# A change to a kernel

A Trainium2 kernel in raw Bass. Each change is traced through the code before it is run; then its result is given, and at the end why.

## The inputs

From the reference program:

~~~python
D_MODEL = 1024
BATCH = 1
SEQ = 128
DEPTH = 2
DEC_BATCH = 1
DEC_SEQ = 128
PAST_LEN = 128
GRID_W = 64
GLA_HEADS = 4
GLA_DK = 64
GLA_DV = 128
GLA_KEY = GLA_HEADS * GLA_DK
GLA_VAL = GLA_HEADS * GLA_DV
GLA_GATE_RANK = 16
GLA_GATE_NORM = 16.0
GLA_CHUNK = 64
CONV_CH = 256
CONV_WIDTH = 31
NA_HEADS = 4
NA_HD = 64
NA_DIM = NA_HEADS * NA_HD
NA_WIN_ROWS = 8
NA_WIN_COLS = 16
NA_QBLOCK = 16
NA_KBLOCK = NA_QBLOCK + NA_WIN_COLS
MIX_WIDTH = GLA_VAL + CONV_CH + NA_DIM
IN_SPLITS = (GLA_KEY, GLA_KEY, GLA_VAL, GLA_VAL, 2 * GLA_GATE_RANK, 2 * CONV_CH, NA_DIM, NA_DIM, NA_DIM)
IN_WIDTH = 2 * GLA_KEY + 2 * GLA_VAL + 2 * GLA_GATE_RANK + 2 * CONV_CH + 3 * NA_DIM
N_EXPERTS = 64
TOP_K = 8
N_GROUPS = 8
TOPK_GROUPS = 4
EXPERT_DIM = 256
SHARED_DIM = 256
ROUTED_SCALE = 2.5
MOE_BLOCK = 128
EPS = 1e-6
kernel_name = 'hybrid_gla_conv_natten_moe_diffusion_step'
~~~

The reference program's inputs, by name, type and shape:

~~~text
x_prompt: float32 [1, 128, 1024]
x_sample: float32 [1, 128, 1024]
state_gla: float32 [1, 2, 2, 4, 64, 128]
cache_na_k: float32 [1, 2, 4, 128, 64]
cache_na_v: float32 [1, 2, 4, 128, 64]
c: float32 [1, 1024]
c_ctx: float32 [1024]
w_ada: float32 [2, 1024, 6144]
b_ada: float32 [2, 6144]
norm_mix: float32 [2, 1024]
norm_ffn: float32 [2, 1024]
w_in: float32 [2, 1024, 2848]
gla_w_gate: float32 [2, 2, 16, 256]
gla_b_gate: float32 [2, 2, 256]
gla_out_norm: float32 [2, 128]
conv_dw: float32 [2, 31, 256]
conv_dw_b: float32 [2, 256]
conv_ln_g: float32 [2, 256]
conv_ln_b: float32 [2, 256]
conv_pw: float32 [2, 256, 256]
na_q_norm: float32 [2, 64]
na_k_norm: float32 [2, 64]
na_rpb: float32 [2, 4, 15, 31]
w_out: float32 [2, 1024, 1024]
router_w: float32 [2, 1024, 64]
router_bias: float32 [2, 64]
exp_w_gate: float32 [2, 64, 1024, 256]
exp_w_up: float32 [2, 64, 1024, 256]
exp_w_down: float32 [2, 64, 256, 1024]
sh_w_gate: float32 [2, 1024, 256]
sh_w_up: float32 [2, 1024, 256]
sh_w_down: float32 [2, 256, 1024]
~~~

## The kernel

This version passes the check below. Parts that the changes do not touch are left out, as marked.

~~~python
import concourse.bass as bass
from concourse import mybir
F32 = mybir.dt.float32
BF16 = mybir.dt.bfloat16
ALU = mybir.AluOpType
ACT = mybir.ActivationFunctionType
AX = mybir.AxisListType
P = 128
D = 1024
KT = D // P
DEPTH = 2
STREAMS = 2
HEADS = 4
DK = 64
DV = 128
PAIRS = HEADS // 2
RANK = 16
CONV_CH = 256
TAPS = 31
HALO = TAPS // 2
GRID_W = 64
WIN_ROWS = 8
WIN_COLS = 16
RPB_COLS = 2 * WIN_COLS - 1
RPB_HEAD = (2 * WIN_ROWS - 1) * RPB_COLS
IN_WIDTH = 2848
EXPERTS = 64
GROUPS = 8
PER_GROUP = EXPERTS // GROUPS
TOP_K = 8
TOP_GROUPS = 4
FF = 256
ROUTED_SCALE = 2.5
EPS = 1e-6
LEVELS = 7
NEVER = -1e30
SLOTS = 4
SLOT = 3 * KT * FF
ADA_CHUNKS = 12
ADA_FIRST = 4
IN_CHUNKS = [(1536, 544), (0, 512), (512, 512), (2080, 768), (1024, 512)]
OUT_CHUNKS = 2
PRE_SLOTS = 3
C_ADA = len(IN_CHUNKS)
C_OUT = C_ADA + ADA_CHUNKS
C_SH = C_OUT + OUT_CHUNKS
PRE = C_SH + 1
ADA_LATER = ADA_CHUNKS - ADA_FIRST
ADA_EARLY = 5
ADA_GLA = 9
UNITS_IN = [(0, 0, 2 * RANK, True, None)] + [(0, 2 * RANK + P * j, P, True, None) for j in range(4)]
UNITS_IN += [(1, P * j, P, True, None) for j in range(4)]
UNITS_IN += [(2, 0, 512, False, st) for st in range(STREAMS)]
UNITS_IN += [(3, c0, w, False, st) for st in range(STREAMS) for c0, w in ((0, 512), (512, 256))]
UNITS_IN += [(4, 0, 512, False, st) for st in range(STREAMS)]
LAST_UNIT = [max(u for u, unit in enumerate(UNITS_IN) if unit[0] == c) for c in range(len(IN_CHUNKS))]
PROJ_BANKS = (2, 3, 6, 7)
STORES = 4
TILE = 32
WIDTHS = [(4,), (1, 1, 1, 1), (2, 2), (3, 1), (2, 2), (1, 1, 1, 1), (3, 1), (2, 2), (2, 2), (1, 1, 1, 1),
          (3, 1), (2, 2), (2, 2), (1, 1, 1, 1), (3, 1), (2, 2), (2, 2), (3, 1), (1, 1, 1, 1), (2, 2), (3, 1),
          (2, 1, 1), (2, 2), (3, 1), (2, 2), (1, 1, 1, 1)]
PASSES = len(WIDTHS)
WIDE = [sum(ws.count(w) for ws in WIDTHS) for w in range(5)]
def placed():
    at = {w: sum(WIDE[w + 1:]) for w in range(1, 5)}
    experts = []
    for ws in WIDTHS:
        first = 0
        experts.append([])
        for w in ws:
            experts[-1].append((at[w], first, w))
            at[w] += 1
            first += w
    return experts
PLACED = placed()
LOADED = [(p, r) for p, experts in enumerate(PLACED) for r, first, w in experts]
EXPERT_PASS = [p for p, r in LOADED]
assert sorted(r for p, r in LOADED) == list(range(EXPERTS)) and all(sum(ws) == P // TILE for ws in WIDTHS)
LEFT_ROUNDS = 2
R_DW, R_DWB, R_LNG, R_LNB, R_ON, R_QN, R_KN, R_END = 0, 31, 32, 33, 34, 35, 36, 37
SIGNALS = """x_loaded c_loaded const_set const_step matrices c_sig c_step first_in0 first_in1
first_in2 first_in3 first_done first_kept first_bias bias_next small_in vec_in norm_in attn_in shared_in chunk_in0 chunk_in1 chunk_in2
gate_in0 gate_in1 gate_in2 gate_in3 down_in0 down_in1 down_in2 down_in3 act_step dve_step ada_done ada_kept bias_in square_done var_ready
root_ready mod_shown h_ready hT_shown hT_ready vec_shown vec_ready proj_done proj_kept z_shown la_log la_ready
conv_sig tap conv_ready convT_shown ctok_ready convB_shown conv_neg cact_ready pw_shown cat_conv nq_ready
kco_ready nT_shown nT_ready bias_ready scores_shown max_ready p_exp p_ready pT_shown pT_ready pv_shown cat_na
gg_sig decay_shown E_ready X_ready pair_shown masked att_ready o_shown go_ready goT_shown cat_gla st_pre
st_exp kd_ready st_shown st_kept mix_shown x_mid logits_shown scored g2_shown g2_kept stored y_out hs1 hs2 hs3 ordered tables_shown
tables_kept sorted_shown order_ready
rest1 rest2 chosen_ready counted places sh_gu sh_silu sh_act sh_turned sh_kept sh_done G_ready
S_ready X_shown X_kept gu_done silu_done act_done turned turn_kept Y_shown Y_kept scattered left_in left_base left_hot left_G left_Xs
left_Xk left_gu left_silu left_act left_turned left_kept left_Ys left_Yk left_done""".split()
def rpb_window(rpb, layer, head, half):
    flat = rpb.rearrange("l h r c -> l (h r c)")
    first = head * RPB_HEAD + (WIN_ROWS - 2 + half) * RPB_COLS + (WIN_COLS - 1) - (GRID_W - 1)
    row = flat[layer, first:first + 1]
    ap = [list(d) for d in row.ap]
    return bass.AP(row.tensor, row.offset, [[1, GRID_W], [RPB_COLS, 2], [1, GRID_W]])
def expert_slot(e):
    return (e + 2) % SLOTS
def build(nc, A):
    def sb(name, shape, dt=F32):
        return nc.alloc_sbuf_tensor(name, shape, dt)
    s = {name: nc.alloc_semaphore(name) for name in SIGNALS}
    ring = sb("ring", [P, SLOTS, SLOT])
    x = sb("x", [P, STREAMS, D])
    ada = sb("ada", [P, ADA_CHUNKS, P])
    h = sb("h", [P, STREAMS, D])
    gbc = sb("gbc", [P, D])
    hT = sb("hT", [P, KT, STREAMS * P])
    mid = sb("mid", [P, 5120])
    qT = mid[:, 0:512].rearrange("p (a n) -> p a n", a=PAIRS)
    kT = mid[:, 512:1024].rearrange("p (a n) -> p a n", a=PAIRS)
    v = mid[:, 1024:2048].rearrange("p (s n) -> p s n", s=STREAMS)
    gg = mid[:, 2048:3072].rearrange("p (s n) -> p s n", s=STREAMS)
    la = mid[:, 3072:4096].rearrange("p (s a n) -> p s a n", s=STREAMS, a=2)
    ci = mid[:, 4096:5120].rearrange("p (a n) -> p a n", a=4)
    lrT = sb("lrT", [33, STREAMS * P])
    nax = sb("nax", [P, STREAMS, 3 * HEADS * DK])
    cat = sb("cat", [P, KT, STREAMS * P])
    sm = sb("sm", [P, 256])
    ident = sb("ident", [P, P])
    flip = sb("flip", [P, P])
    pick = sb("pick", [P, 4, STREAMS, P])
    mf = sb("mf", [P, LEVELS + 1, P])
    mb = sb("mb", [P, LEVELS + 1, P])
    suf = sb("suf", [P, 2, P])
    maskf = sb("maskf", [P, LEVELS + 1, P], BF16)
    maskb = sb("maskb", [P, LEVELS, P], BF16)
    maskr = sb("maskr", [P, P])
    tri8 = sb("tri8", [P, GROUPS, GROUPS])
    zero = sb("zero", [P, P])
    cs = sb("cs", [P, KT, 32])
    craw = sb("craw", [P, 3, 2, KT])
    vec = sb("vec", [R_END, CONV_CH])
    vecT = sb("vecT", [P, 2, R_END])
    wg = sb("wg", [33, 2 * HEADS * DK])
    s0 = sb("s0", [P, 2, HEADS, DV])
    gk = sb("gk", [P, DK])
    wpw = sb("wpw", [P, 2, CONV_CH])
    wr = sb("wr", [P, KT, EXPERTS])
    rbias = sb("rbias", [P, EXPERTS])
    hpad = sb("hpad", [P, 2, STREAMS, P + 2 * HALO])
    gate = sb("gate", [P, STREAMS, EXPERTS])
    ones = sb("ones", [P, P])
    wanted = sb("wanted", [P, LEFT_ROUNDS * P])
    caps = sb("caps", [P, EXPERTS])
    expert_no = sb("expert_no", [P, EXPERTS])
    class Scratch:
        def __init__(self, base):
            self.base, self.at = base, 0
        def take(self, n):
            self.at += n
            return self.base[:, self.at - n:self.at]
# ... lines 156 to 174 left out
    E = h[:, :, :].rearrange("p s (l n) -> p s l n", n=P)
    X = hT[:, :, :].rearrange("p k n -> p (k n)").rearrange("p (b l n) -> p b l n", b=2, n=P)
# ... lines 177 to 188 left out
    Y = hTf[:, 0:D]
    tmf = tm[:].rearrange("p l n -> p (l n)")
    G = [tmf[:, 128 * b:128 * (b + 1)].bitcast(BF16).rearrange("p (s n) -> p s n", s=STREAMS)
         for b in range(2)]
    S = tmf[:, 384:640].rearrange("p (s n) -> p s n", s=STREAMS)
# ... lines 194 to 196 left out
    biased = naf[:, 128:256].rearrange("p (s n) -> p s n", s=2)
    chosen = naf[:, 256:384].rearrange("p (s n) -> p s n", s=2)
    top = naf[:, 384:512].rearrange("p (s g n) -> p s g n", s=2, n=8)
    ties = naf[:, 1092:1220].rearrange("p (s g n) -> p s g n", s=2, n=8)
    beats = naf[:, 1220:1348].rearrange("p (s g n) -> p s g n", s=2, n=8)
    grp = naf[:, 640:656].rearrange("p (s g) -> p s g", s=2)
    place = naf[:, 700:828].rearrange("p (s e) -> p s e", s=2)
    load = naf[0:EXPERTS, 836:900]
    left_i = naf[0:EXPERTS, 900:964].bitcast(mybir.dt.int32)
    any_left = naf[0:EXPERTS, 692:693]
    any_left_i = naf[0:EXPERTS, 693:694].bitcast(mybir.dt.int32)
    own_load = naf[0:EXPERTS, 1092:1156]
    own_key = naf[0:EXPERTS, 1156:1220]
    keys = naf[0:EXPERTS, 1220:1284]
    order = naf[0:EXPERTS, 1284:1348]
    order_i = naf[0:EXPERTS, 1348:1412].bitcast(mybir.dt.int32)
    load_rank = naf[0:EXPERTS, 1412:1413]
    sel = naf[:, 964:1092].rearrange("p (s e) -> p s e", s=2)
    rank, best = (naf[:, at:at + 16].rearrange("p (s n) -> p s n", s=2) for at in (656, 672))
    tot = naf[:, 688:690]
    ps = nc.alloc_psum_tensor("ps", [P, 8, 512], F32)
    def bank(b, lo=0, hi=512):
        return ps[:, b, lo:hi]
    const_steps = [0]
    def step(ins):
        const_steps[0] += 1
        ins.then_inc(s["const_step"], 1)
    def steps_done(eng):
        eng.wait_ge(s["const_step"], const_steps[0])
    def keep(view, cond, fill, base, pattern, mult):
        step(nc.gpsimd.affine_select(out=view, in_=view, compare_op=cond, fill=fill, base=base,
                                     pattern=pattern, channel_multiplier=mult))
    def number(view, pattern, base=0, mult=0):
        step(nc.gpsimd.iota(view, pattern, base=base, channel_multiplier=mult,
                            allow_small_or_imprecise_dtypes=True))
    def halves(lv):
        w = P >> (lv + 1)
        return ([t[:, lv, :].rearrange("p (b a r) -> p b a r", a=2, r=w)[:, :, a, :]
                 for t in (mf, mb, maskf, maskb)] for a in range(2))
    def ada_product(w, out):
        for kt in range(KT):
            for c in range(4):
                last = nc.tensor.matmul(out[32 * c:32 * (c + 1), :], cs[:, kt, :], w[:, kt, P * c:P * (c + 1)],
                                        start=(kt == 0), stop=(kt == KT - 1))
        return last
    def ada_weights(slot):
        return ring[:, slot, 0:KT * 512].rearrange("p (k n) -> p k n", k=KT)
    def ada_columns(which, n):
        return A["w_ada"][which, :, 512 * n:512 * (n + 1)].rearrange("(p k) n -> p k n", k=KT)
    def load_bias(eng, which, lo, hi, sem):
        for c in range(4):
            eng.dma_start(ada[32 * c + 2:32 * c + 3, lo:hi, :],
                          A["b_ada"][bass.ds(which, 1), :].rearrange("l (n c m) -> l n c m", c=4, m=P)[:, lo:hi, c, :])\
               .then_inc(sem, 16)
    CONSTANTS = ((cs, 0.0), (ident, 0.0), (flip, 0.0), (pick, 0.0), (mf, 1.0), (mb, 1.0), (suf, 1.0), (maskf, 1.0),
                 (maskb, 1.0), (maskr, 0.0), (tri8, 1.0), (zero, 0.0), (s0, 0.0), (wg, 0.0), (lrT, 1.0), (hpad, 0.0),
                 (ones, 1.0)) + tuple(
                     (caps[:, sum(WIDE[w + 1:]):sum(WIDE[w:])], float(TILE * w)) for w in range(1, 5))
    first_in = [s["first_in0"], s["first_in1"], s["first_in2"], s["first_in3"]]
    with nc.Block() as block:
        @block.gpsimd
        def _(pool):
            number(wanted[:], [[1, LEFT_ROUNDS * P]])
            number(expert_no[:], [[0, EXPERTS]], mult=1)
            pool.wait_ge(s["const_set"], len(CONSTANTS))
            keep(ident[:], ALU.not_equal, 1.0, 0, [[-1, P]], 1)
            keep(flip[:], ALU.not_equal, 1.0, -(P - 1), [[1, P]], 1)
            for c in range(4):
                for st in range(STREAMS):
                    keep(pick[:, c, st, :], ALU.not_equal, 1.0, -(32 * c + st), [[0, P]], 1)
            keep(mf[:, LEVELS, :], ALU.is_ge, 0.0, 0, [[1, P]], -1)
            keep(mb[:, LEVELS, :], ALU.is_ge, 0.0, 0, [[-1, P]], 1)
            keep(suf[:, 0, :], ALU.is_ge, 0.0, -1, [[-1, P]], 1)
            keep(suf[:, 1, :], ALU.is_ge, 0.0, -1, [[1, P]], -1)
            step(nc.gpsimd.memset(maskf[:, LEVELS, :], 0.0))
            rows = [maskr[64 * half:64 * half + 64, :].rearrange("p (r k) -> p r k", k=GRID_W) for half in range(2)]
            for half in range(2):
                steps_done(pool)
                keep(rows[half][:, :, 0:48], ALU.is_ge, NEVER, -(GRID_W - 1 - 8), [[0, 2], [1, 48]], 1)
            steps_done(pool)
            keep(tri8[:], ALU.is_ge, 0.0, -1, [[1, GROUPS], [-1, GROUPS]], 0)
            steps_done(pool)
            for c in range(4):
                for st in range(STREAMS):
                    keep(pick[:, c, st, :], ALU.not_equal, 1.0, -(32 * c + 2), [[0, P]], 1)
            keep(maskf[:, LEVELS, :], ALU.not_equal, 2.0, 0, [[-1, P]], 1)
            for half in range(2):
                steps_done(pool)
                keep(rows[half][:, :, 16:64], ALU.is_ge, NEVER, GRID_W - 1 + 7 - 16, [[0, 2], [-1, 48]], -1)
            steps_done(pool)
        @block.sync
        def _(sp):
            sp.dma_start(craw[:, 0, 0, :], A["c_ctx"].rearrange("(p k) -> p k", k=KT)).then_inc(s["c_loaded"], 16)
            sp.dma_start(craw[:, 0, 1, :], A["c"][0].rearrange("(p k) -> p k", k=KT)).then_inc(s["c_loaded"], 16)
            for n in range(ADA_FIRST):
                sp.dma_start(ada_weights(n), ada_columns(0, n)).then_inc(first_in[n], 16)
            for st, name in ((0, "x_prompt"), (1, "x_sample")):
                sp.dma_start(x[:, st, :], A[name][0]).then_inc(s["x_loaded"], 16)
            sp.wait_ge(s["x_loaded"], 32)
        @block.tensor
        def _(pe):
            pe.wait_ge(s["c_step"], 1)
            for n in range(ADA_FIRST):
                pe.wait_ge(first_in[n], 16)
                ada_product(ada_weights(n), ps[:, n, 0:P]).then_inc(s["first_done"], 1)
        @block.scalar
        def _(act):
            act.wait_ge(s["c_loaded"], 32)
            nc.scalar.activation(craw[:, 1], craw[:, 0], ACT.Sigmoid).then_inc(s["c_sig"], 1)
            for n in range(ADA_FIRST):
                act.wait_ge(s["first_done"], n + 1)
                nc.scalar.copy(ada[:, n, :], ps[:, n, 0:P]).then_inc(s["first_kept"], 1)
            act.wait_ge(s["first_kept"], ADA_FIRST)
            load_bias(act, 0, 0, ADA_FIRST, s["first_bias"])
            act.wait_ge(s["first_bias"], 64)
        @block.vector
        def _(dve):
            for t, val in CONSTANTS:
                nc.vector.memset(t[:], val).then_inc(s["const_set"], 1)
            dve.wait_ge(s["c_sig"], 1)
            dve.wait_ge(s["const_set"], 1)
            nc.vector.tensor_tensor(cs[:, :, 0:2].rearrange("p k s -> p s k"), craw[:, 0], craw[:, 1],
                                    ALU.mult).then_inc(s["c_step"], 1)
    def dma_in(eng, out, in_, sem):
        eng.dma_start(out, in_).then_inc(sem, 16)
    def pre_slot(n):
        return n % PRE_SLOTS
    def pre_loaded(eng, n):
        eng.wait_ge(chunk_in[pre_slot(n)], 16 * (n // PRE_SLOTS + 1))
    def load_gate_up(eng, slot, weights, sem):
        for j, w in enumerate(weights):
            dma_in(eng, slot[:, KT * FF * j:KT * FF * (j + 1)].rearrange("p (k n) -> p k n", k=KT),
                   w.rearrange("(p k) n -> p k n", k=KT), sem)
    def load_down(eng, slot, w, sem):
        dma_in(eng, slot[:, 2 * KT * FF:SLOT].rearrange("p (j n) -> p j n", j=2),
               w.rearrange("(p j) n -> p j n", j=2), sem)
    def gate_up(slot, k):
        return slot[:, 0:2 * KT * FF].rearrange("p (a k n) -> p a k n", a=2, k=KT)[:, :, k, :]
    def down(slot, j, half):
        return slot[:, 2 * KT * FF:SLOT].rearrange("p (j n) -> p j n", j=2)[:, j, 512 * half:512 * (half + 1)]
    def chunk_used(eng, n):
        if n < C_ADA:
            eng.wait_ge(s["proj_done"], LAST_UNIT[n] + 1)
        elif n < C_OUT:
            eng.wait_ge(s["ada_done"], n - C_ADA + 1)
        elif n < C_SH:
            eng.wait_ge(s["mix_shown"], 2 * (n - C_OUT + 1))
        else:
            eng.wait_ge(s["sh_done"], STREAMS)
# ... lines 346 to 348 left out
    N_SMALL, N_VEC, N_ATTN = 18, 8, 2 * HEADS + 2
# ... lines 350 to 352 left out
    with nc.Block() as block:
# ... lines 354 to 411 left out
            def gate_up_free(k):
                slot = expert_slot(k)
                if k >= SLOTS:
                    sp.wait_ge(s["gu_done"], EXPERT_PASS[k - SLOTS] + 1)
                elif slot < PRE_SLOTS:
                    chunk_used(sp, max(n for n in range(PRE) if pre_slot(n) == slot))
                else:
                    sp.wait_ge(s["st_kept"], 1)
                    sp.wait_ge(s["go_ready"], STREAMS)
                    sp.wait_ge(s["stored"], 16 * STORES * (layer + 1))
# ... lines 422 to 436 left out
        def rsqrt_dve(dve, link, k, ss, v, r0, t, r, scale):
            nc.vector.tensor_scalar(v, ss, scale, EPS, ALU.mult, ALU.add).then_inc(s["var_ready"], 1)
            dve.wait_ge(s["root_ready"], k + 1)
            link(nc.vector.tensor_tensor(t, r0, r0, ALU.mult))
            link(nc.vector.tensor_tensor(t, t, v, ALU.mult))
            link(nc.vector.tensor_scalar(t, t, -0.5, 1.5, ALU.mult, ALU.add))
            link(nc.vector.tensor_tensor(r, r0, t, ALU.mult))
        def rsqrt_act(act, link, k, v, r0):
            act.wait_ge(s["var_ready"], k + 1)
            link(nc.scalar.activation(r0, v, ACT.Ln))
            nc.scalar.activation(r0, r0, ACT.Exp, scale=-0.5).then_inc(s["root_ready"], 1)
        def numbers(k, part):
            at, n = ((0, 2), (20, 16), (10, 2), (100, 4), (120, 4), (140, 2))[k]
            return sm[:, at + n * part:at + n * (part + 1)]
        N_IN, N_QK, N_CONV, N_GLA, N_FFN = 0, 1, 2, 3, 5
# ... lines 452 to 470 left out
        def ada_bank(m):
            return bank(m % 2 if m < ADA_EARLY else 4 + m % 2 if m < ADA_GLA else 5, 0, P)
        @block.tensor
        def _(pe):
            mm = nc.tensor.matmul
            def show(n, st, b):
                for c in range(4):
                    last = mm(bank(b, P * c, P * (c + 1)), pick[:, c, st, :], ada[:, n, :], start=True, stop=True)
                return last
            def modulation(k):
                for st in range(STREAMS):
                    for half in range(2):
                        show(6 * k + 2 + half, st, 4 * st + half)
                    for half in range(2):
                        last = show(6 * k + half, st, 4 * st + 2 + half)
                    last.then_inc(s["mod_shown"], 1)
            def turn_h(k):
                for st in range(STREAMS):
                    pe.wait_ge(s["h_ready"], STREAMS * k + st + 1)
                    ht = h[:, st, :].rearrange("t (p k) -> t k p", k=KT)
                    for kt in range(KT):
                        last = nc.tensor.transpose(bank(4 * st + kt // 4, P * (kt % 4), P * (kt % 4 + 1)),
                                                   ht[:, kt, :], ident[:])
                    last.then_inc(s["hT_shown"], 1)
            def ada_step(m):
                pre_loaded(pe, C_ADA + m)
                if m == 0:
                    pe.wait_ge(s["la_ready"], STREAMS)
                elif m == ADA_EARLY + 1:
                    pe.wait_ge(s["cat_conv"], 1)
                elif m > ADA_GLA:
                    pe.wait_ge(s["ada_kept"], m)
                elif m != ADA_EARLY and m > 1:
                    pe.wait_ge(s["ada_kept"], m - 1)
                ada_product(ada_weights(pre_slot(C_ADA + m)), ada_bank(m)).then_inc(s["ada_done"], 1)
# ... lines 506 to 609 left out
            def decays(g):
                st, a, dr = g // 4, g // 2 % 2, g % 2
                if g:
                    pe.wait_ge(s["E_ready"], g)
                m = (mf, mb)[dr]
                for b in range(2):
                    last = mm(bank(b), la[:, st, dr, P * a:P * (a + 1)],
                              m[:, 4 * b:4 * (b + 1), :].rearrange("p l n -> p (l n)"), start=True, stop=True)
                last.then_inc(s["decay_shown"], 1)
# ... lines 619 to 672 left out
            def mix(half, st, tiles):
                w = ada_weights(pre_slot(C_OUT + half))
                for kt in tiles:
                    last = mm(bank(PROJ_BANKS[2 * half + st]), cat[:, kt, P * st:P * (st + 1)], w[:, kt, :],
                              start=(kt == HEADS), stop=(kt == HEADS - 1))
                return last
# ... lines 679 to 744 left out
            def gather(X_bank, onehot, half):
                for k in range(KT // 2):
                    for st in range(STREAMS):
                        for part in range(3):
                            last = mm(bank(X_bank, P * k, P * (k + 1)), hs[:, part, st, KT // 2 * half + k, :],
                                      onehot[:, st],
                                      start=(st == 0 and part == 0), stop=(st == STREAMS - 1 and part == 2))
                return last
            def tiles(p):
                k0 = EXPERT_PASS.index(p)
                return [(TILE * (first + i), expert_slot(k0 + c))
                        for c, (r, first, w) in enumerate(PLACED[p]) for i in range(w)]
            def gate_up_pass(b, tiles):
                for kt in range(KT):
                    for first, slot in tiles:
                        last = mm(ps[first:first + TILE, 4, :], X_e[:, b, kt, first:first + TILE],
                                  gate_up(ring[:, slot, :], kt), start=(kt == 0), stop=(kt == KT - 1))
                return last
            def turn_weights():
                for st in range(STREAMS):
                    nc.tensor.transpose(bank(5, FF + P * st, FF + P * (st + 1)),
                                        S[:, st], ident[:])
            def turn_acts():
                a_in = acts[:, 0, :].rearrange("t (p j) -> t j p", j=2)
                for j in range(2):
                    last = nc.tensor.transpose(bank(5, P * j, P * (j + 1)), a_in[:, j, :], ident[:])
                return last
            def down_pass(tiles, half):
                for j in range(2):
                    for first, slot in tiles:
                        last = mm(ps[first:first + TILE, 7, :], turn[:, P * j + first:P * j + first + TILE],
                                  down(ring[:, slot, :], j, half), start=(j == 0), stop=(j == 1))
                return last
            def scatter():
                for st in range(STREAMS):
                    for half in range(2):
                        last = mm(bank(2 * st + half), turn[:, FF + P * st:FF + P * (st + 1)],
                                  Y[:, 512 * half:512 * (half + 1)], start=False, stop=False, skip_group_check=True)
                return last
# ... lines 784 to 799 left out
                                  start=False, stop=False, skip_group_check=True)
                last.then_inc(s["sh_done"], 1)
            for p in range(PASSES):
                q = p % 2
                used = [EXPERT_PASS.index(p) + c for c in range(len(PLACED[p]))]
                for k in used:
                    pe.wait_ge(gate_in[expert_slot(k)], 32 * (k // SLOTS + 1))
                pe.wait_ge(s["X_kept"], 2 * p + 2)
                gate_up_pass(q, tiles(p)).then_inc(s["gu_done"], 1)
                if p:
                    pe.wait_ge(s["Y_kept"], 2 * p)
                    scatter().then_inc(s["scattered"], 1)
                pe.wait_ge(s["S_ready"], p + 1)
                turn_weights()
                pe.wait_ge(s["act_done"], p + 1)
                turn_acts().then_inc(s["turned"], 1)
                if p + 1 < PASSES:
                    pe.wait_ge(s["G_ready"], p + 2)
                    gather(6, G[1 - q], 0).then_inc(s["X_shown"], 1)
                for k in used:
                    pe.wait_ge(down_in[expert_slot(k)], 16 * (k // SLOTS + 1))
                pe.wait_ge(s["turn_kept"], p + 1)
                down_pass(tiles(p), 0).then_inc(s["Y_shown"], 1)
                if p + 1 < PASSES:
                    pe.wait_ge(s["X_kept"], 2 * p + 3)
                    gather(6, G[1 - q], 1).then_inc(s["X_shown"], 1)
                pe.wait_ge(s["Y_kept"], 2 * p + 1)
                down_pass(tiles(p), 1).then_inc(s["Y_shown"], 1)
            pe.wait_ge(s["Y_kept"], 2 * PASSES)
            scatter().then_inc(s["scattered"], 1)
            left_any = pe.value_load(any_left_i[0:1, 0:1], min_val=0, max_val=STREAMS * P)
            with pe.If(left_any > 0):
                pe.wait_ge(s["scattered"], PASSES)
                pe.sem_inc(s["left_done"], 1)
                left_tiles = [(TILE * i, 0) for i in range(P // TILE)]
                with pe.Fori(0, EXPERTS) as k:
                    tokens = pe.value_load(left_i[0:1, bass.ds(k, 1)], min_val=0, max_val=STREAMS * P)
                    for r in range(LEFT_ROUNDS):
                        m = k * LEFT_ROUNDS + r + 1
                        with pe.If(tokens > P * r):
                            pe.wait_ge(s["left_G"], m)
                            gather(6, G[0], 0).then_inc(s["left_Xs"], 1)
                            turn_weights()
                            pe.wait_ge(s["left_Xk"], m * 2 - 1)
                            gather(6, G[0], 1).then_inc(s["left_Xs"], 1)
                            pe.wait_ge(s["left_Xk"], m * 2)
                            pe.wait_ge(s["left_in"], k * 48 + 48)
                            gate_up_pass(0, left_tiles).then_inc(s["left_gu"], 1)
                            pe.wait_ge(s["left_act"], m)
                            turn_acts().then_inc(s["left_turned"], 1)
                            pe.wait_ge(s["left_kept"], m)
                            down_pass(left_tiles, 0).then_inc(s["left_Ys"], 1)
                            pe.wait_ge(s["left_Yk"], m * 2 - 1)
                            down_pass(left_tiles, 1).then_inc(s["left_Ys"], 1)
                            pe.wait_ge(s["left_Yk"], m * 2)
                            scatter().then_inc(s["left_done"], 1)
                            pe.wait_ge(s["left_done"], m + 1)
                        with pe.Else():
                            for name, n in (("left_Xs", 2), ("left_gu", 1), ("left_turned", 1), ("left_Ys", 2),
                                            ("left_done", 1)):
                                pe.sem_inc(s[name], n)
        @block.scalar
        def _(act):
            count = [0]
            def link(ins):
                count[0] += 1
                ins.then_inc(s["act_step"], 1)
                act.wait_ge(s["act_step"], count[0])
            def two(b):
                return ps[:, b:b + 2, :].rearrange("p b n -> p (b n)")
            def squares(k):
                for st in range(STREAMS):
                    if k == N_FFN:
                        act.wait_ge(s["x_mid"], 3 + st)
                    last = nc.scalar.activation(h[:, st, :], x[:, st, :], ACT.Square,
                                                accum_out=numbers(k, 0)[:, st:st + 1])
                last.then_inc(s["square_done"], 1)
            def keep_hT(k):
                for st in range(STREAMS):
                    act.wait_ge(s["hT_shown"], STREAMS * k + st + 1)
                    nc.scalar.copy(hT[:, :, P * st:P * (st + 1)], two(4 * st).rearrange("p (k n) -> p k n", n=P))\
                      .then_inc(s["hT_ready"], 1)
            squares(0)
            rsqrt_act(act, link, N_IN, numbers(N_IN, 1), numbers(N_IN, 2))
            def keep_ada(m):
                act.wait_ge(s["ada_done"], m + 1)
                nc.scalar.copy(ada[:, (ADA_FIRST + m) % ADA_CHUNKS, :], ada_bank(m)).then_inc(s["ada_kept"], 1)
            keep_hT(0)
            for u, (c, c0, w, by_channel, st) in enumerate(UNITS_IN):
                act.wait_ge(s["proj_done"], u + 1)
                b = PROJ_BANKS[u % len(PROJ_BANKS)]
                wide = bank(b, 0, STREAMS * P)
                if u == 0:
                    last = nc.scalar.copy(lrT[0:2 * RANK, :], ps[0:2 * RANK, b, 0:STREAMS * P])
                elif c == 0:
                    last = nc.scalar.copy(ci[:, u - 1, :], wide)
                elif c == 1 and u < 7:
                    last = nc.scalar.mul(qT[:, u - 5, :], wide, float(DK) ** -0.5)
                elif c == 1:
                    last = nc.scalar.copy(kT[:, u - 7, :], wide)
                else:
                    last = nc.scalar.copy(((v, nax, gg)[c - 2])[:, st, c0:c0 + w], bank(b, 0, w))
                last.then_inc(s["proj_kept"], 1)
                if u == LAST_UNIT[3]:
                    rsqrt_act(act, link, N_QK, numbers(N_QK, 1), numbers(N_QK, 2))
                if u == 3:
                    act.wait_ge(s["vec_shown"], 1)
                    nc.scalar.copy(vecT[:], bank(5, 0, 2 * 64).rearrange("p (c r) -> p c r", c=2)[:, :, 0:R_END])\
                      .then_inc(s["vec_ready"], 1)
                if u == 4:
                    for st2 in range(STREAMS):
                        act.wait_ge(s["z_shown"], st2 + 1)
                        z = la[:, st2, :, :].rearrange("p a n -> p (a n)")
                        link(nc.scalar.activation(z, bank(st2), ACT.Abs))
                        link(nc.scalar.activation(z, z, ACT.Exp, scale=-1.0))
# ... lines 915 to 996 left out
                last = nc.scalar.copy(g2[:, st, :], two(4 * st))
            last.then_inc(s["g2_kept"], 1)
            for part, left, done in ((1, "rest1", "hs2"), (2, "rest2", "hs3")):
                for st in range(STREAMS):
                    act.wait_ge(s[left], st + 1)
                    nc.scalar.copy(hs[:, part, st], h[:, st, :].rearrange("t (n k) -> t k n", k=KT))\
                      .then_inc(s[done], 1)
            for st in range(STREAMS):
                if st == 1:
                    act.wait_ge(s["tables_shown"], 1)
                    nc.scalar.copy(tables, ps[0:EXPERTS, 6, :].rearrange("p (a n) -> p a n", a=4))\
                      .then_inc(s["tables_kept"], 1)
                act.wait_ge(s["sh_gu"], st + 1)
                nc.scalar.activation(silu[:, st, :], bank(4 + st, 0, FF), ACT.Silu).then_inc(s["sh_silu"], 1)
            def keep_X(b, half):
                return nc.scalar.copy(X_e[:, b, KT // 2 * half:KT // 2 * (half + 1), :],
                                      bank(6).rearrange("p (k n) -> p k n", n=P))
            act.wait_ge(s["X_shown"], 1)
            keep_X(0, 0).then_inc(s["X_kept"], 1)
            for st in range(STREAMS):
                act.wait_ge(s["sh_turned"], st + 1)
                nc.scalar.copy(sh_actT[:, st, :], bank(4 + st, 0, FF)).then_inc(s["sh_kept"], 1)
            act.wait_ge(s["X_shown"], 2)
            keep_X(0, 1).then_inc(s["X_kept"], 1)
            act.wait_ge(s["sh_done"], STREAMS)
            act.wait_ge(s["places"], 1)
            for p in range(PASSES):
                act.wait_ge(s["gu_done"], p + 1)
                act.wait_ge(s["sh_act"], STREAMS)
                nc.scalar.activation(silu[:, 0, :], bank(4, 0, FF), ACT.Silu).then_inc(s["silu_done"], 1)
                act.wait_ge(s["turned"], p + 1)
                nc.scalar.copy(turn, bank(5)).then_inc(s["turn_kept"], 1)
                if p + 1 < PASSES:
                    for half in range(2):
                        act.wait_ge(s["X_shown"], 2 * p + 3 + half)
                        keep_X(1 - p % 2, half).then_inc(s["X_kept"], 1)
            left_any = act.value_load(any_left_i[0:1, 0:1], min_val=0, max_val=STREAMS * P)
            with act.If(left_any > 0):
                with act.Fori(0, EXPERTS) as k:
                    tokens = act.value_load(left_i[0:1, bass.ds(k, 1)], min_val=0, max_val=STREAMS * P)
                    for r in range(LEFT_ROUNDS):
                        m = k * LEFT_ROUNDS + r + 1
                        with act.If(tokens > P * r):
                            act.wait_ge(s["left_done"], m)
                            if r == 0:
                                e = act.value_load(order_i[0:1, bass.ds(k, 1)], min_val=0, max_val=EXPERTS - 1)
                                load_gate_up(act, ring[:, 0, :],
                                             [A[w][layer, bass.ds(e, 1)][0] for w in ("exp_w_gate", "exp_w_up")],
                                             s["left_in"])
                                load_down(act, ring[:, 0, :], A["exp_w_down"][layer, bass.ds(e, 1)][0], s["left_in"])
                            for half in range(2):
                                act.wait_ge(s["left_Xs"], m * 2 - 1 + half)
                                keep_X(0, half).then_inc(s["left_Xk"], 1)
                            act.wait_ge(s["left_gu"], m)
                            nc.scalar.activation(silu[:, 0, :], bank(4, 0, FF), ACT.Silu).then_inc(s["left_silu"], 1)
                            act.wait_ge(s["left_turned"], m)
                            nc.scalar.copy(turn, bank(5)).then_inc(s["left_kept"], 1)
                        with act.Else():
                            for name, n in (("left_Xk", 2), ("left_silu", 1), ("left_kept", 1)):
                                act.sem_inc(s[name], n)
                            if r == 0:
                                act.sem_inc(s["left_in"], 48)
        @block.vector
        def _(dve):
            count = [0]
            def link(ins):
                count[0] += 1
                ins.then_inc(s["dve_step"], 1)
                dve.wait_ge(s["dve_step"], count[0])
            tt, ts, stt = nc.vector.tensor_tensor, nc.vector.tensor_scalar, nc.vector.scalar_tensor_tensor
            def two(b):
                return ps[:, b:b + 2, :].rearrange("p b n -> p (b n)")
            tmflat = tm[:].rearrange("p l n -> p (l n)")
            def modulate(k, norm):
                dve.wait_ge(s["square_done"], k + 1)
                rsqrt_dve(dve, link, norm, *[numbers(norm, j) for j in range(5)], 1.0 / D)
                dve.wait_ge(s["norm_in"], 16 * (k + 1))
                for st in range(STREAMS):
                    dve.wait_ge(s["mod_shown"], STREAMS * k + st + 1)
                    link(stt(out=tmflat, in0=two(4 * st), scalar=1.0, in1=gbc[:], op0=ALU.add, op1=ALU.mult))
                    link(stt(out=h[:, st, :], in0=x[:, st, :], scalar=numbers(norm, 4)[:, st:st + 1], in1=tmflat,
                             op0=ALU.mult, op1=ALU.mult))
                    tt(h[:, st, :], h[:, st, :], two(4 * st + 2), ALU.add).then_inc(s["h_ready"], 1)
            modulate(0, N_IN)
            for st in range(STREAMS):
                dve.wait_ge(s["la_log"], st + 1)
                z = la[:, st, :, :].rearrange("p a n -> p (a n)")
                link(stt(out=z, in0=bank(st), scalar=0.0, in1=z, op0=ALU.min, op1=ALU.subtract))
                ts(z, z, 1.0 / 16.0, None, ALU.mult).then_inc(s["la_ready"], 1)
            dve.wait_ge(s["conv_sig"], 1)
            for c in range(2):
                link(tt(hpad[:, c, :, HALO:HALO + P], ci[:, c, :].rearrange("p (s t) -> p s t", s=2),
                        csig[:, c, :].rearrange("p (s t) -> p s t", s=2), ALU.mult))
            dve.wait_ge(s["vec_ready"], 1)
            for t in range(TAPS):
                for c in range(2):
                    k = 2 * t + c
                    shifted = hpad[:, c, :, t:t + P]
                    wt = vecT[:, c, R_DW + t:R_DW + t + 1]
                    if t == 0:
                        ins = ts(cacc[:, c, :, :], shifted, wt, vecT[:, c, R_DWB:R_DWB + 1], ALU.mult, ALU.add)
                    else:
                        dve.wait_ge(s["tap"], k - 1)
                        ins = stt(out=cacc[:, c, :, :], in0=shifted, scalar=wt, in1=cacc[:, c, :, :],
                                  op0=ALU.mult, op1=ALU.add)
                    ins.then_inc(s["tap"], 1)
            dve.wait_ge(s["tap"], 2 * TAPS)
            nc.vector.memset(sm[:, 176:177], 0.0).then_inc(s["conv_ready"], 1)
            dve.wait_ge(s["proj_kept"], LAST_UNIT[3] + 1)
            dve.wait_ge(s["hT_ready"], STREAMS)
            link(tt(sq, nax[:, :, 0:512], nax[:, :, 0:512], ALU.mult))
            link(nc.vector.tensor_reduce(numbers(N_QK, 0), sq.rearrange("p s (g d) -> p (s g) d", d=DK), AX.X, ALU.add))
            rsqrt_dve(dve, link, N_QK, *[numbers(N_QK, j) for j in range(5)], 1.0 / DK)
            r = numbers(N_QK, 4)
            link(ts(r.rearrange("p (s g) -> p s g", s=2)[:, :, 0:HEADS], r.rearrange("p (s g) -> p s g", s=2)[:, :, 0:HEADS],
                    float(DK) ** -0.5, None, ALU.mult))
            for st in range(STREAMS):
                last = tt(nq[:, st, :].rearrange("p (g d) -> p g d", d=DK),
# ... lines 1115 to 1238 left out
            link(nc.vector.tensor_copy(own_load, ps[0:EXPERTS, 2, 192:192 + EXPERTS]))
            link(stt(out=own_key, in0=own_load, scalar=-float(EXPERTS), in1=expert_no[0:EXPERTS, :], op0=ALU.mult,
                     op1=ALU.add))
            link(ts(keys, ps[0:EXPERTS, 2, 128:128 + EXPERTS], -float(EXPERTS), None, ALU.mult))
            link(tt(keys, keys, wanted[0:EXPERTS, 0:EXPERTS], ALU.add))
            link(tt(keys, own_key, keys, ALU.is_gt))
# ... lines 1245 to 1248 left out
            link(nc.vector.tensor_copy(load, ps[0:EXPERTS, 7, 320:320 + EXPERTS]))
            link(tt(load, load, caps[0:EXPERTS, :], ALU.subtract))
            link(ts(load, load, 0.0, None, ALU.max))
            nc.vector.tensor_copy(left_i, load)
# ... lines 1253 to 1257 left out
            def runs(p):
                out = []
                for r, first, w in PLACED[p]:
                    if out and out[-1][0] + out[-1][3] == r and out[-1][2] == w:
                        out[-1][3] += 1
                    else:
                        out.append([r, first, w, 1])
                return [(r, TILE * first, TILE * w, n) for r, first, w, n in out]
            def spread(t, r, cap, n):
                return t[:, :, r:r + n].unsqueeze(3).broadcast_to([P, STREAMS, n, cap])
            def onehot(out, p):
                for r, first, cap, n in runs(p):
                    last = tt(out[:, :, first:first + n * cap].rearrange("p s (n c) -> p s n c", n=n),
                              wanted[:, 0:cap].unsqueeze(1).unsqueeze(1).broadcast_to([P, STREAMS, n, cap]),
                              spread(place, r, cap, n), ALU.is_equal)
                return last
            def weigh(hot, p):
                for r, first, cap, n in runs(p):
                    last = tt(S[:, :, first:first + n * cap].rearrange("p s (n c) -> p s n c", n=n),
                              hot[:, :, first:first + n * cap].rearrange("p s (n c) -> p s n c", n=n),
                              spread(gate, r, cap, n), ALU.mult)
                return last
            dve.wait_ge(s["places"], 1)
            onehot(G[0], 0).then_inc(s["G_ready"], 1)
            onehot(G[1], 1).then_inc(s["G_ready"], 1)
            dve.wait_ge(s["G_ready"], 1)
            weigh(G[0], 0).then_inc(s["S_ready"], 1)
            for st in range(STREAMS):
                dve.wait_ge(s["sh_silu"], st + 1)
                tt(acts[:, st, :], silu[:, st, :], bank(4 + st, FF, 2 * FF), ALU.mult).then_inc(s["sh_act"], 1)
            dve.wait_ge(s["sh_turned"], STREAMS)
            for p in range(PASSES):
                dve.wait_ge(s["silu_done"], p + 1)
                tt(acts[:, 0, :], silu[:, 0, :], bank(4, FF, 2 * FF), ALU.mult).then_inc(s["act_done"], 1)
                dve.wait_ge(s["Y_shown"], 2 * p + 1)
                nc.vector.tensor_copy(Y[:, 0:512], bank(7)).then_inc(s["Y_kept"], 1)
                if p + 1 < PASSES:
                    dve.wait_ge(s["G_ready"], p + 2)
                    weigh(G[(p + 1) % 2], p + 1).then_inc(s["S_ready"], 1)
                if p + 2 < PASSES:
                    dve.wait_ge(s["S_ready"], p + 1)
                    onehot(G[p % 2], p + 2).then_inc(s["G_ready"], 1)
                dve.wait_ge(s["Y_shown"], 2 * p + 2)
                nc.vector.tensor_copy(Y[:, 512:1024], bank(7)).then_inc(s["Y_kept"], 1)
            left_any = dve.value_load(any_left_i[0:1, 0:1], min_val=0, max_val=STREAMS * P)
            with dve.If(left_any > 0):
                tt(place, place, caps[:].unsqueeze(1).broadcast_to([P, STREAMS, EXPERTS]), ALU.subtract)\
                  .then_inc(s["left_base"], 1)
                dve.wait_ge(s["left_base"], 1)
                with dve.Fori(0, EXPERTS) as k:
                    tokens = dve.value_load(left_i[0:1, bass.ds(k, 1)], min_val=0, max_val=STREAMS * P)
                    for r in range(LEFT_ROUNDS):
                        m = k * LEFT_ROUNDS + r + 1
                        with dve.If(tokens > P * r):
                            dve.wait_ge(s["left_done"], m)
                            tt(G[0], wanted[:, P * r:P * (r + 1)].unsqueeze(1).broadcast_to([P, STREAMS, P]),
                               place[:, :, bass.ds(k, 1)].broadcast_to([P, STREAMS, P]), ALU.is_equal)\
                              .then_inc(s["left_hot"], 1)
                            dve.wait_ge(s["left_hot"], m)
                            tt(S, G[0], gate[:, :, bass.ds(k, 1)].broadcast_to([P, STREAMS, P]), ALU.mult)\
                              .then_inc(s["left_G"], 1)
                            dve.wait_ge(s["left_silu"], m)
                            tt(acts[:, 0, :], silu[:, 0, :], bank(4, FF, 2 * FF), ALU.mult).then_inc(s["left_act"], 1)
                            for half in range(2):
                                dve.wait_ge(s["left_Ys"], m * 2 - 1 + half)
                                nc.vector.tensor_copy(Y[:, 512 * half:512 * (half + 1)], bank(7))\
                                  .then_inc(s["left_Yk"], 1)
                        with dve.Else():
                            for name, n in (("left_hot", 1), ("left_G", 1), ("left_act", 1), ("left_Yk", 2)):
                                dve.sem_inc(s[name], n)
                dve.wait_ge(s["left_done"], LEFT_ROUNDS * EXPERTS + 1)
            dve.wait_ge(s["scattered"], PASSES)
            for st in range(STREAMS):
                link(tt(tmflat, two(2 * st), g2[:, st, :], ALU.mult))
                link(tt(x[:, st, :], x[:, st, :], tmflat, ALU.add))
        @block.gpsimd
        def _(pool):
            with pool.If(layer < 1):
                for lv in range(LEVELS):
                    w = P >> (lv + 1)
                    nb = P // (2 * w)
                    early, late = halves(lv)
                    blocks = [[-2 * w, nb], [0, w]]
                    keep(late[0], ALU.is_ge, 0.0, -w, blocks, 1)
                    keep(early[0], ALU.is_ge, 0.0, -1, [[-2 * w, nb], [-1, w]], 1)
                    keep(early[1], ALU.is_ge, 0.0, 0, [[-2 * w, nb], [-1, w]], 1)
                    keep(late[1], ALU.is_ge, 0.0, -w, blocks, 1)
                    keep(late[2], ALU.is_ge, 0.0, 0, blocks, 1)
                    step(nc.gpsimd.memset(early[2], 0.0))
                    keep(early[3], ALU.is_ge, 0.0, -w, blocks, 1)
                    step(nc.gpsimd.memset(late[3], 0.0))
                steps_done(pool)
                for lv in range(LEVELS):
                    w = P >> (lv + 1)
                    nb = P // (2 * w)
                    early, late = halves(lv)
                    blocks_up = [[2 * w, nb], [0, w]]
                    tok_up = [[2 * w, nb], [1, w]]
                    keep(late[0], ALU.is_ge, 0.0, w, tok_up, -1)
                    keep(early[0], ALU.is_ge, 0.0, w - 1, blocks_up, -1)
                    keep(early[1], ALU.is_ge, 0.0, w - 1, blocks_up, -1)
                    keep(late[1], ALU.is_ge, 0.0, w - 1, tok_up, -1)
                    keep(late[2], ALU.is_ge, 0.0, w - 1, blocks_up, -1)
                    keep(early[3], ALU.is_ge, 0.0, 2 * w - 1, blocks_up, -1)
                steps_done(pool)
                pool.sem_inc(s["matrices"], 1)
            with pool.Else():
                pool.sem_inc(s["matrices"], 1)
            pool.wait_ge(s["attn_in"], 16 * N_ATTN)
            nc.gpsimd.tensor_tensor(biasr, biasr, maskr[:].unsqueeze(1).broadcast_to([P, HEADS, P]), ALU.add)\
              .then_inc(s["bias_ready"], 1)
            pool.wait_ge(s["small_in"], 16 * N_SMALL)
            pool.wait_ge(s["nq_ready"], 1)
            nc.gpsimd.tensor_tensor(kco.rearrange("p (h d) -> p h d", h=HEADS),
                                    nq[:, 0, 256:512].rearrange("p (h d) -> p h d", h=HEADS),
                                    gk[:].unsqueeze(1).broadcast_to([P, HEADS, DK]), ALU.mult).then_inc(s["kco_ready"], 1)
            pool.wait_ge(s["kco_ready"], 1)
            dma_in(pool, A["new_cache_na_k"][0, layer].rearrange("h t d -> t h d"),
                   kco.rearrange("p (h d) -> p h d", h=HEADS), s["stored"])
            dma_in(pool, A["new_cache_na_v"][0, layer].rearrange("h t d -> t h d"),
                   nax[:, 0, 512:768].rearrange("p (h d) -> p h d", h=HEADS), s["stored"])
            pool.wait_ge(s["pv_shown"], 1)
            pool.wait_ge(s["X_ready"], 1)
            for g in range(1, 8):
                decayed(pool, nc.gpsimd.tensor_tensor, g)
# ... lines 1383 to 1396 left out
        def _(pool):
            for name in SIGNALS:
                if name not in ("stored", "const_step", "x_loaded", "c_sig", "c_step", "y_out", "c_loaded", "const_set",
                                "first_in0", "first_in1", "first_in2", "first_in3", "first_done", "first_kept",
                                "first_bias"):
                    pool.sem_clear(s[name])
# ... lines 1403 to 1405 left out
        def _(sp):
            sp.dma_start(A["y_prompt"][0], x[:, 0, :]).then_inc(s["y_out"], 16)
            sp.dma_start(A["y_sample"][0], x[:, 1, :]).then_inc(s["y_out"], 16)
            sp.wait_ge(s["y_out"], 32)
_INS = ["x_prompt", "x_sample", "state_gla", "cache_na_k", "cache_na_v", "c", "c_ctx", "w_ada", "b_ada", "norm_mix",
# ... lines 1411 to 1413 left out
_OUTS = [("y_prompt", (1, 128, 1024)), ("y_sample", (1, 128, 1024)), ("new_state_gla", (1, 2, 2, 4, 64, 128)),
         ("new_cache_na_k", (1, 2, 4, 128, 64)), ("new_cache_na_v", (1, 2, 4, 128, 64))]
def kernel(**inputs):
# ... lines 1417 to 1421 left out
    for name in _INS:
        a = _np.ascontiguousarray(inputs[name])
        arrays[f"in_{name}"] = a
        tensors[name] = nc.dram_tensor(f"in_{name}", a.shape, F32, kind="ExternalInput").ap()
    for name, shape in _OUTS:
        tensors[name] = nc.dram_tensor(f"out_{name}", shape, F32, kind="ExternalOutput").ap()
# ... lines 1428 to 1431 left out
~~~

## The check

Each version is built for the chip and then run in the instruction-level simulator with its race detector on. The run must end, and the outputs must be finite and agree with the reference within bounds. A version can fail by a data race, a semaphore race, a deadlock, NaN or inf, wrong values, a read of memory that it has not written, or a refusal by the build. The simulator fills memory that was never written with NaN and refuses most reads of bytes that still belong to an earlier tile.

## Change 1, to the kernel above

~~~diff
--- before.py
+++ after.py
@@ -57,9 +57,7 @@
 PROJ_BANKS = (2, 3, 6, 7)
 STORES = 4
 TILE = 32
-WIDTHS = [(4,), (1, 1, 1, 1), (2, 2), (3, 1), (2, 2), (1, 1, 1, 1), (3, 1), (2, 2), (2, 2), (1, 1, 1, 1),
-          (3, 1), (2, 2), (2, 2), (1, 1, 1, 1), (3, 1), (2, 2), (2, 2), (3, 1), (1, 1, 1, 1), (2, 2), (3, 1),
-          (2, 1, 1), (2, 2), (3, 1), (2, 2), (1, 1, 1, 1)]
+WIDTHS = [(1, 1, 1, 1)] * 16
 PASSES = len(WIDTHS)
 WIDE = [sum(ws.count(w) for ws in WIDTHS) for w in range(5)]
 def placed():
@@ -251,7 +249,7 @@
     CONSTANTS = ((cs, 0.0), (ident, 0.0), (flip, 0.0), (pick, 0.0), (mf, 1.0), (mb, 1.0), (suf, 1.0), (maskf, 1.0),
                  (maskb, 1.0), (maskr, 0.0), (tri8, 1.0), (zero, 0.0), (s0, 0.0), (wg, 0.0), (lrT, 1.0), (hpad, 0.0),
                  (ones, 1.0)) + tuple(
-                     (caps[:, sum(WIDE[w + 1:]):sum(WIDE[w:])], float(TILE * w)) for w in range(1, 5))
+                     (caps[:, sum(WIDE[w + 1:]):sum(WIDE[w:])], float(TILE * w)) for w in range(1, 5) if WIDE[w])
     first_in = [s["first_in0"], s["first_in1"], s["first_in2"], s["first_in3"]]
     with nc.Block() as block:
         @block.gpsimd
~~~

### Trace

1. Hunk one makes `WIDTHS` sixteen `(1, 1, 1, 1)` rows. This alters PASSES, WIDE, PLACED, EXPERT_PASS, ring use, G/S runs, all per-pass counts and `caps`. Hunk two drops empty `caps` memsets from CONSTANTS, which touches `caps` and `const_set`.

2. Tables. PASSES is 16 and WIDE is [0, 64, 0, 0, 0]. `at[1]` starts at sum(WIDE[2:]) = 0. Pass 0 holds ranks 0–3, pass 7 holds 28–31 and pass 15 holds 60–63. Both asserts hold: 64 sorted ranks, and each row sums to 4.

3. Constants. Only w = 1 survives the filter, giving `caps[:, 0:64]` = 32.0. Every column is written before `tt(load, load, caps...)`. CONSTANTS has 17 + 1 = 18 entries, and Pool waits for `len(CONSTANTS)`, also 18. The filter prevents zero-width memsets.

4. Can pass 0 starve, since it now needs four ring slots? `(e + 2) % 4` gives slots 2, 3, 0, 1. With PRE = 20, slot 1 waits for chunk 19, hence `sh_done` = 2. PE increments that before the pass loop. Slot 3 waits for `st_kept`, `go_ready` and `stored`, from earlier work. For k = 4, `gu_done` >= 1 comes from pass 0, which needs no k = 4 load. The SP down-load lines are left out, so their exact order is not judged. No cycle shows in the printed lines.

5. One-hots. `runs(0)` returns (0, 0, 32, 4), filling columns 0–127; pass 7 gives (28, 0, 32, 4) and pass 15 gives (60, 0, 32, 4). PE scatters once in each of passes 1–15 and once after, so `scattered` reaches 16 = PASSES. `X_kept` reaches 32, which pass 15 awaits as 2*15+2. `Y_kept` reaches 32. These counts close.

6. Do tokens past place 31 get lost? Total assignments are 256 * 8 = 2048 per layer against 64 * 32 = 2048 places. Any uneven routing leaves some over, so `left_any > 0` is effectively certain. The rest is `load - 32`, and `place - caps` shifts it to begin at 0. Two rounds cover 256 tokens, so capacity is sufficient.

7. Left loop, m = 1 (k = 0, r = 0). PE waits for `scattered` 16 and raises `left_done` to 1. DVE then rewrites G[0] and S, and ACT loads ring slot 0, last used in pass 15. `left_in` gets 48. PE holds on `left_G`, `left_Xk` 1 and 2, `left_in` 48 and `left_act` 1. Banks 6, 5, 4 and 7 were drained under `X_kept`, `turn_kept`, `act_done` and `Y_kept`. The entry is ordered.

8. What does ACT do after m = 1? It issues `nc.scalar.copy(turn, bank(5)).then_inc(s["left_kept"], 1)`. With 1 to 128 leftover tokens, r = 1 takes Else and runs `act.sem_inc(s[name], n)` for `left_kept`. No wait lies between. Semaphore ops run on the sequencer; the Trainium skill's PSUM page says a sequencer increment after an engine instruction marks dispatch, not completion. So `left_kept` can become 1 from Else while the copy still writes `turn`. PE's `pe.wait_ge(s["left_kept"], 1)` then admits `down_pass` reading `turn`. Two different increments can meet one wait.

9. Does something close it? `tokens` is loaded once per k, before r = 0, and the r = 1 branch tests only a register. PE's own taken branch ends with `pe.wait_ge(s["left_done"], m + 1)` before its Else can increment; ACT has no counterpart. Whether the builder drains at a branch is not printed.

10. DVE has the same shape. Its last taken operation is the Y[:, 512:1024] copy incrementing `left_Yk`; Else then adds 2. At m = 1 the count can go 1 → 3 before that copy lands, so `left_Yk` >= 2 can admit `scatter()` early. A middle trip with leftovers repeats this at 2m.

11. Ends. On tail experts with no leftovers, all engines take Else; `left_in` gains 48 there. `left_done` finishes at 1 + 128 = 129, matching `LEFT_ROUNDS * EXPERTS + 1`. No deadlock appears.

12. Weighing: tables, slots and pass counts close. The change drives execution through the leftover loop, where ACT and DVE Else increments are unordered with their preceding engine completions. The first met is `left_kept` at m = 1, a semaphore race, with the `turn` data race as its consequence. Doubt remains over whether branches or `sem_inc` are lowered with an engine drain; if they are, the version would pass. The forecast is a semaphore race.

Verdict before the run: it fails with a semaphore race (chance of passing: 46 in 100).

### Result

The version failed with a semaphore race.

~~~text
SemaphoreRace: PE (I-5064) waits for semaphore $238 left_kept >= 1, which can be met by Activation (I-5709) (incremented it to 1) and also by Activation (I-5738) (incremented it to 2): on hardware the wait may pass after either.
~~~

## Trying a fix

Step 8 found it: PE's wait for `left_kept` >= 1 may be met by Activation's copy (I-5709, to 1) or by the later Else increment (I-5738, to 2). Step 10's `left_Yk` has the same slip. Each taken branch must await its own last count.

~~~diff
--- before.py
+++ after.py
@@ -1050,4 +1050,5 @@
                             act.wait_ge(s["left_turned"], m)
                             nc.scalar.copy(turn, bank(5)).then_inc(s["left_kept"], 1)
+                            act.wait_ge(s["left_kept"], m)
                         with act.Else():
                             for name, n in (("left_Xk", 2), ("left_silu", 1), ("left_kept", 1)):
@@ -1321,4 +1322,5 @@
                                 nc.vector.tensor_copy(Y[:, 512 * half:512 * (half + 1)], bank(7))\
                                   .then_inc(s["left_Yk"], 1)
+                            dve.wait_ge(s["left_Yk"], m * 2)
                         with dve.Else():
                             for name, n in (("left_hot", 1), ("left_G", 1), ("left_act", 1), ("left_Yk", 2)):
~~~

Each Else increment now follows the increments counted by PE's waits for `left_kept` >= m and `left_Yk` >= 2m. Both new waits ask only for counts that their own engine's issued operations reach, so neither can deadlock. The other leftover semaphores are ordered through replies between PE, ACT and DVE, or by the engine's own wait, as PE's for `left_done`. What remains is a hidden fault later in the leftover loop, such as wrong values or a race in left-out lines; that risk looks modest. Chance of passing: 84 in 100.

The patched version passed the check.

The patch cures the reported `left_kept` race in the simulator, and it was not run on a chip. The `left_Yk` hunk was not tested alone, so its need is unproven by the runs. ACT and DVE give up running into Else before their last copy completes. Waits at the head of each Else, for `m - 1` and `m * 2 - 2`, would order the same increments.

## Why change 1 failed

The message says that the wait may pass after either increment, and the Trainium skill's PSUM page gives the reason: a sequencer increment follows dispatch, not completion, of the engine instruction before it. An extra increment is safe once ordered after the wait, or after the increments that the wait counted; the Else increment of `left_kept` was ordered after neither. On a chip `down_pass` could read a half-written `turn`, so harm is expected (not run). Before the change the mixed widths likely left nothing over, and `act.If(left_any > 0)` kept these lines from running.

The trace in hindsight. The trace's forecast of a semaphore race was right. Step 8 decided it, and the recounts of steps 3, 5 and 11 agree: 18 constants, 16 passes, `X_kept` 32, `left_done` 129.

The failing run settles the doubt in steps 9 and 12: the checker sees no drain at the branch that orders the increments. Step 10's second fault, on `left_Yk` at 2m, follows from the code but was not reported; the patched version orders it with DVE's wait for its own count. Step 4 left the SP down loads unjudged because those lines are left out; the failing run stopped at the race, but the patched version ran to its end without a deadlock. Step 6 rested on uneven routing, which the failing run bears out by reaching the loop.

To carry over. When a change makes a formerly idle branch run, check each `sem_inc` in its Else against the last engine instruction that increments the same semaphore in the taken branch before it, and look for a wait between the two that proves that instruction complete or its consumer past its wait.
